# A change to a kernel

A Trainium2 kernel in raw Bass. Each change is traced through the code before it is run; then its result is given, and at the end why.

## The inputs

From the reference program:

~~~python
D_MODEL = 1024
BATCH = 1
SEQ = 256
DEPTH = 2
N_META = 16
DEEPNORM_ALPHA = (2 * DEPTH) ** 0.25
DEEPNORM_BETA = (8 * DEPTH) ** -0.25
LN_EPS = 1e-5
RG_WIDTH = 1344
RG_BLOCKS = 8
RG_BLOCK_W = RG_WIDTH // RG_BLOCKS
RG_CONV_W = 4
RG_C = 8.0
GLA_HEADS = 4
GLA_DK = D_MODEL // 2 // GLA_HEADS
GLA_DV = D_MODEL // GLA_HEADS
GLA_QK = GLA_HEADS * GLA_DK
GLA_VD = GLA_HEADS * GLA_DV
GLA_RANK = 16
GLA_TAU = 16.0
GLA_CHUNK = 64
GLA_PAD = (-N_META) % GLA_CHUNK
D_FF = 3584
N_EXPERTS = 8
TOP_K = 2
N_REC = (DEPTH + 1) // 2
N_GLA = DEPTH // 2
DEPTH_2 = 1
CHUNK = 64
Q_BLOCK = 128
EPS = 1e-6
MLA_HEADS = 8
MLA_NOPE = 64
MLA_ROPE = 32
MLA_QK = MLA_NOPE + MLA_ROPE
MLA_V = 64
MLA_Q_LORA = 384
MLA_KV_LORA = 256
ROPE_THETA = 10000.0
DIFF_HEADS = 4
DIFF_HEAD_DIM = 64
DIFF_V = 2 * DIFF_HEAD_DIM
REL_BUCKETS = 32
REL_MAX_DIST = 128
MIX_WIDTH = MLA_HEADS * MLA_V + DIFF_HEADS * DIFF_V
IN_WIDTH = sum(IN_WIDTHS)
IN_SPLITS = np.cumsum(IN_WIDTHS)[:-1].tolist()
N_GROUPS = 4
def setup_inputs(seed=0):
    out = dict(first_inputs(seed))
    for name, value in second_inputs(seed + 1).items():
        if name != "x":
            out[name + "_2"] = value
    return out
def setup_inputs(seed=0):
    import zlib
    import numpy as np
    out = dict(_drawn_inputs(seed))
    spreads = {}
    factors = {'rg_b_gates': 8.0,
     'gla_b_gate': 3.771,
     'gla_norm_g': 8.0,
     'b_ada_2': 2.726,
     'norm1_g_2': 6.603,
     'mla_cq_g_2': 8.0,
     'mla_ckv_g_2': 8.0,
     'mla_q_g_2': 8.0,
     'mla_k_g_2': 8.0,
     'diff_q_g_2': 8.0,
     'diff_k_g_2': 8.0,
     'lambda_q1_2': 8.0,
     'lambda_k1_2': 7.549,
     'lambda_q2_2': 8.0,
     'lambda_k2_2': 5.703,
     'diff_subln_g_2': 4.345,
     'norm2_g_2': 2.77,
     'b_rg_2': 7.099,
     'b_re_2': 8.0}
    for name, (base, spread) in spreads.items():
        noise = np.random.default_rng([zlib.crc32(name.encode()), seed]).standard_normal(out[name].shape)
        drawn = base * np.exp(spread * noise) if base else spread * noise
        out[name] = __import__('jax').numpy.asarray(drawn.astype(out[name].dtype))
    for name, factor in factors.items():
        out[name] = (out[name] * factor).astype(out[name].dtype)
    return out
~~~

## The kernel

This version passes the check below. Parts that the changes do not touch are left out, as marked.

~~~python
from contextlib import ExitStack
import math
import numpy as np
import concourse.bass as bass
from concourse import mybir
F32 = mybir.dt.float32
F32R = mybir.dt.float32r
I32 = mybir.dt.int32
U32 = mybir.dt.uint32
ALU = mybir.AluOpType
ACT = mybir.ActivationFunctionType
AX = mybir.AxisListType
# ... lines 13 to 15 left out
T = 272
CW = 2048
NRAW, NSPL = 4, 3
# ... lines 19 to 27 left out
TILES = [(2, 16, 0), (0, 128, 16), (1, 128, 144)]
XTILES = [(0, 128, 16), (1, 128, 144)]
QTILES = [(0, 128, 0), (1, 128, 128)]
C_ID, C_CM, C_SM, C_AM, C_IF, C_UP, C_IO, C_END = 0, 128, 256, 528, 912, 928, 1056, 1312
# ... lines 32 to 49 left out
    def up(self, *keys, by=1):
        self.n += by
        for key in keys:
            self.value[key] = self.n
        return by
    def label(self, key):
        self.value[key] = self.n
    def at(self, *key):
        return 1 if Sig.counting else self.value[key]
# ... lines 59 to 64 left out
    def take(self, e, *key):
        while self.back[self.turn] is None:
            self.turn = (self.turn + 1) % 8
        i = self.turn
        self.turn = (i + 1) % 8
        for sig, *mark in self.back[i]:
            e.wait_ge(sig.s, sig.at(*mark))
        self.back[i] = None
        assert not Sig.counting or key not in self.of, key
        self.of[key] = i
        return self.ps[i]
    def give(self, key, *backs):
        self.back[self.of[key]] = backs
# ... lines 78 to 89 left out
    def __init__(self, raw, hi, lo, pe, name=""):
        self.raw, self.hi, self.lo, self.pe, self.name = raw, hi, lo, pe, name
        self.chunks, self.split, self.index, self.stop, self.kept = [], [], {}, None, set()
    def add(self, key, rows, n, pieces, split=True, zero=False, keep=False):
# ... lines 94 to 101 left out
        for sig in (*self.raw, *((self.hi, self.lo) if self.hi is not None else ())):
            sig.n = 0
def build(nc, d, out):
    ctx = ExitStack()
    sem = lambda name: ctx.enter_context(nc.semaphore(name))
    sb = lambda name, shape, dt=F32: ctx.enter_context(nc.sbuf_tensor(name, shape, dt))
    pe, act, dve, pool = (Sig(sem(f"s_{n}_done")) for n in ("pe", "act", "dve", "pool"))
    bank = Banks([ctx.enter_context(nc.psum_tensor(f"ps{i}", [128, 512], F32)) for i in range(8)])
    landed = {n: Sig(sem(f"s_{n}_in")) for n in (
        "ident", "x", "vec", "row", "cst", "ln0", "ln1", "ln2", "ln3", "rw1", "rw2", "wgu", "bgr", "ngb", "pos0", "pos1",
        "posr", "relb", "small", "br", "out")}
    M = Stream([Sig(sem(f"s_raw{i}_in")) for i in range(NRAW)], Sig(sem("s_hi")), Sig(sem("s_lo")), pe)
    cst = sb("cst", [128, C_END])
    with ExitStack() as own:
        right = lambda name, shape, dt=F32: own.enter_context(nc.sbuf_tensor(name, shape, dt, side="right"))
        xh = right("xh", [128, 8, T], F32R)
        xl = right("xl", [128, 8, T], F32R)
# ... lines 119 to 123 left out
    right = lambda name, shape, dt=F32: ctx.enter_context(nc.sbuf_tensor(name, shape, dt, side="right"))
# ... lines 125 to 132 left out
    rs = sb("rs", [128, 2, 32])
    rtmp = sb("rtmp", [128, 32])
    rwr = sb("rwr", [128, 8, 32])
    rwh = sb("rwh", [128, 8, 32], F32R)
    rwl = sb("rwl", [128, 8, 32], F32R)
# ... lines 138 to 144 left out
    row1 = sb("row1", [128, 512])
    flags = sb("flags", [128, 2], I32)
    idn = cst[:, C_ID:C_ID + 128]
# ... lines 148 to 154 left out
    def plan_ada(n):
        for _ in range(n):
            j = next(n_ada)
            M.add(("ada", j), 128, CW, by_rows(w_ada, 256 * j, 8, 256), split=False)
# ... lines 159 to 175 left out
    for j in range(14):
        M.add(("ffn", "g", j), 128, CW, by_rows(d["ffn_w_in"][0], 256 * j, 8, 256))
        M.add(("ffn", "u", j), 128, CW, by_rows(d["ffn_w_in"][0], 3584 + 256 * j, 8, 256))
        if j == 0:
            plan_ada(2)
        elif j in FFN_ADA:
            plan_ada(1)
    for j in range(14):
        M.add(("ffn", "d", j), 128, CW, by_blocks(d["ffn_w_out"][0], j, 128), keep=True)
    plan_ada(3)
# ... lines 186 to 195 stand in the diff
            M.add((nm, j), 128, CW, by_rows(w_gl, o + 256 * j, 8, 256))
    for j in range(4):
        plan_ada((3, 1, 0, 0)[j])
        M.add(("go", j), 128, CW, by_blocks(d["gla_w_out"][0], j, 128))
    plan_ada(3)
# ... lines 201 to 260 left out
    main.pe, main.act, main.dve, main.S, main.bank = pe, act, dve, R1, bank
    second = Main()
    second.pe, second.act, second.dve, second.S, second.bank = pe, act, dve, R2, bank
    ROUNDS1, ROUNDS2 = ("m1b", "m1c", "m1d"), ("m2b", "m2c", "m2d")
    again1, again2 = Again("m1", NRING1, plan_first, ROUNDS1), Again("m2", NRING, plan_pairs, ROUNDS2)
    at = [0]
# ... lines 267 to 271 left out
    def ph(name, shape, dt=F32):
        return phase_ctx[0].enter_context(nc.sbuf_tensor(f"{name}_{at[0]}", shape, dt))
# ... lines 274 to 282 left out
    I = ph("I", [112, 12, T])
# ... lines 284 to 290 left out
    ngb = ph("ngb", [128, 1024])
# ... lines 292 to 299 left out
    kot = ph("kot", [128, 3, 512])
    vt = ph("vt", [128, 3, 1024])
    rt = ph("rt", [128, 2, 1024])
# ... lines 303 to 330 left out
# ... lines 331 to 336 stand in the diff
# ... lines 337 to 357 left out
    w2 = dict(hh=ph("hh", [128, 2, 8, 128], F32R), hl=ph("hl", [128, 2, 8, 128], F32R), ah=ph("ah", [128, 2, 4, 128]),
              sg=ph("sg", [128, 2, 512]), sel=ph("sel", [128, 2, 2, 128], F32R), selT=ph("selT", [128, 3, 2, 128], F32R),
# ... lines 360 to 366 stand in the diff
    phase_ctx[0].close()
    def mm3(e, o, lh, ll, rh, rl, start, stop):
        e.matmul(o, lh, rh, start=start, stop=False)
        e.matmul(o, lh, rl, start=False, stop=False)
        return e.matmul(o, ll, rh, start=False, stop=stop)
    def weights(e, S, key):
        i = S.index[key]
        _, rows, n, _, s, _ = S.chunks[i]
# ... lines 375 to 377 left out
        e.wait_ge(S.lo.s, S.lo.at(s))
# ... lines 379 to 381 left out
    def split_hi(e, S, s):
        if s >= (len(S.split) if S.stop is None else S.stop):
            return
        i = S.split[s]
        _, rows, n, _, _, _ = S.chunks[i]
        e.wait_ge(S.raw[i % NRAW].s, S.raw[i % NRAW].at(i))
        if s >= NSPL:
            e.wait_ge(S.pe.s, S.pe.at("used", S.split[s - NSPL]))
        e.activation(whi[0:rows, s % NSPL, 0:n], raw[0:rows, i % NRAW, 0:n], ACT.Copy).then_inc(S.hi.s, S.hi.up((s,)))
    def split_lo(e, S, s):
        if s >= (len(S.split) if S.stop is None else S.stop):
            return
        i = S.split[s]
        _, rows, n, _, _, _ = S.chunks[i]
        e.wait_ge(S.hi.s, S.hi.at(s))
        e.tensor_tensor(wlo[0:rows, s % NSPL, 0:n], raw[0:rows, i % NRAW, 0:n], whi[0:rows, s % NSPL, 0:n].bitcast(F32),
                        ALU.subtract).then_inc(S.lo.s, S.lo.up((s,)))
    def load_chunks(e, S, first, last):
        for i in range(first, last):
            _, rows, n, pieces, s, zero = S.chunks[i]
# ... lines 402 to 420 left out
    def act_turn(e, key, tiles, nk, hi, gain=None, shift=None, tmp=None):
        c0, c1 = min(c for _, _, c in tiles), max(c + n for _, n, c in tiles)
        for k in range(nk):
            p, o = bank(key, k)[:, c0:c1], hi[:, k, c0:c1]
            if shift is not None:
                x = tmp[:, k % 2, 0:c1 - c0]
                if k % 2:
                    e.wait_ge(pe.s, pe.at(key, "T", k))
                    if k >= 2:
                        e.wait_ge(dve.s, dve.at(key, "lo", k - 2))
                    e.activation(x, p, ACT.Identity, bias=shift(k), scale=gain(k)).then_inc(act.s, act.up())
                    e.wait_ge(act.s, act.n)
                else:
                    e.wait_ge(dve.s, dve.at(key, "x", k))
                e.activation(o, x, ACT.Copy).then_inc(act.s, act.up((key, "hi", k)))
                continue
            e.wait_ge(pe.s, pe.at(key, "T", k))
            if gain is not None and gain(k) is not None:
                e.activation(o, p, ACT.Copy, scale=gain(k)).then_inc(act.s, act.up((key, "hi", k)))
            else:
                e.activation(o, p, ACT.Copy).then_inc(act.s, act.up((key, "hi", k)))
    def dve_turn(e, key, tiles, nk, hi, lo, gain=None, shift=None, tmp=None):
        c0, c1 = min(c for _, _, c in tiles), max(c + n for _, n, c in tiles)
        for k in range(nk):
            p, oh, ol = bank(key, k)[:, c0:c1], hi[:, k, c0:c1], lo[:, k, c0:c1]
            x = p
            if shift is not None:
                x = tmp[:, k % 2, 0:c1 - c0]
                if k % 2 == 0:
                    e.wait_ge(pe.s, pe.at(key, "T", k))
                    if k >= 2:
                        e.wait_ge(dve.s, dve.at(key, "lo", k - 2))
                    e.tensor_scalar(x, p, gain(k), shift(k), ALU.mult, ALU.add).then_inc(dve.s, dve.up((key, "x", k)))
            e.wait_ge(act.s, act.at(key, "hi", k))
            if shift is None and gain is not None and gain(k) is not None:
                e.scalar_tensor_tensor(ol, p, gain(k), oh.bitcast(F32), ALU.mult, ALU.subtract).then_inc(dve.s, dve.up((key, "lo", k)))
            else:
                e.tensor_tensor(ol, x, oh.bitcast(F32), ALU.subtract).then_inc(dve.s, dve.up((key, "lo", k)))
# ... lines 459 to 464 left out
        for _ in range(3):
# ... lines 466 to 472 left out
        for key in keys:
# ... lines 474 to 478 left out
    def pe_modulation(e, j0, n):
# ... lines 480 to 501 left out
    def act_modulation(e, j0, n):
        def columns(j):
            e.wait_ge(pe.s, pe.at("adac", j))
            for i in range(2):
                ins = e.activation(modc[:, 2 * j + i:2 * j + i + 1], bank("adac", j)[:, i:i + 1], ACT.Identity,
                                   bias=colA[:, 64 + 2 * j + i:65 + 2 * j + i])
                ins.then_inc(act.s, act.up(("ada_col", j)))
        for j in range(j0, j0 + n):
            e.wait_ge(pe.s, pe.at("ada", j))
            if j >= 2:
                e.wait_ge(pe.s, pe.at("adac", j - 2))
            e.activation(ada_row[j % 2], bank("ada", j)[:, 0:256], ACT.Copy).then_inc(act.s, act.up(("ada_row", j)))
            if j:
                columns(j - 1)
        if j0 + n == 24:
            columns(23)
# ... lines 518 to 524 left out
    rows = lambda t: 16 if t == 2 else 128
    def dve_ln(e, key, tiles, ready, s, n_split, sums=True):
# ... lines 527 to 539 left out
        for t, n, _ in tiles:
# ... lines 541 to 543 left out
        for t, n, _ in tiles:
# ... lines 545 to 550 left out
        for _ in range(n_split):
            split_lo(e, M, s)
            s += 1
        for t, n, _ in tiles:
# ... lines 555 to 558 left out
    def act_ln(e, key):
        e.wait_ge(dve.s, dve.at(key, "stat"))
        e.activation(h[:, 0, :], h[:, 0, :], ACT.Identity, bias=rs[:, 0, 0:1], scale=rs[:, 1, 0:1]).then_inc(act.s, act.up((key, "norm")))
    def pool_ln(e, i, *after):
        sig = landed[f"ln{i}"]
# ... lines 564 to 567 left out
    def dve_ln_finish(e, key, i, tiles):
        e.wait_ge(landed[f"ln{i}"].s, landed[f"ln{i}"].at("all"))
        for t, n, _ in tiles:
            a = h[0:n, t, :]
            e.tensor_tensor(a, a, lng[0:n, :], ALU.mult).then_inc(dve.s, dve.up())
        e.wait_ge(dve.s, dve.n)
        for t, n, _ in tiles:
            a = h[0:n, t, :]
            e.tensor_tensor(a, a, lnb[0:n, :], ALU.add).then_inc(dve.s, dve.up((key, "full")))
# ... lines 577 to 590 left out
    def pool_setup(e):
        sig = landed["vec"]
        for o, n, s in ((0, 4, d["rg_conv_w"][0]), (4, 1, d["rg_conv_b"]), (5, 2, d["rg_b_gates"][0]), (7, 1, d["rg_lambda"])):
            e.dma_start(vec[o:o + n, :], s).then_inc(sig.s, sig.up(("all",), by=16))
        sig = landed["row"]
# ... lines 596 to 615 left out
    def pe_setup(e):
        e.wait_ge(landed["ident"].s, landed["ident"].at("all"))
        e.wait_ge(landed["x"].s, landed["x"].at("all"))
        pe_turn(e, "x0", src_h, TILES, 8)
    def pe_vectors(e):
        e.wait_ge(landed["vec"].s, landed["vec"].at("all"))
# ... lines 622 to 627 left out
        e.wait_ge(landed["row"].s, landed["row"].at("all"))
        e.transpose(p[:, 0:128], rowA, idn)
# ... lines 630 to 638 stand in the diff
        e.activation(sp[:, 0, :], sp[:, 0, :], ACT.Exp, scale=-1.0).then_inc(act.s, act.up(("elam",)))
        e.wait_ge(dve.s, dve.at("col"))
        e.activation(silp[:, :, 0:1], silc.unsqueeze(2), ACT.Silu).then_inc(act.s, act.up(("silc",)))
# ... lines 642 to 650 stand in the diff
        e.tensor_copy(colA[:, :], bank("col")[:, 0:128]).then_inc(dve.s, dve.up())
# ... lines 652 to 690 left out
    def pe_rg(e):
# ... lines 692 to 707 left out
        for j in range(6):
# ... lines 709 to 717 left out
            ins.then_inc(pe.s, pe.up(("ro",), used(M, ("ro", j))))
# ... lines 719 to 724 left out
        e.wait_ge(act.s, act.at("ln0", "norm"))
        e.wait_ge(dve.s, dve.at("ln0", "norm"))
        pe_turn(e, "x1", src_h, TILES, 8)
        pe.label(("end_rg",))
    def act_rg(e):
        s = NSPL
        def behind(m):
# ... lines 732 to 738 stand in the diff
# ... lines 739 to 741 left out
            e.activation(X1[:, m, 3:275], p, ACT.Copy).then_inc(act.s, act.up())
            e.activation(X2[:, m, :], p, ACT.Identity, bias=vT[:, m, 4:5], scale=vT[:, m, 3:4]).then_inc(act.s, act.up(("conv", m)))
# ... lines 744 to 751 stand in the diff
# ... lines 752 to 754 left out
            split_hi(e, M, s)
# ... lines 756 to 773 left out
        def behind_y(m):
            e.wait_ge(dve.s, dve.at("ym", m))
            e.activation(xch[:, m, :], I[:, m, :], ACT.Copy).then_inc(act.s, act.up(("yh", m)))
        for m in range(12):
            if m in (7, 9, 11):
                split_hi(e, M, s)
# ... lines 780 to 783 left out
# ... lines 784 to 800 stand in the diff
    def dve_rg(e):
        s = NSPL
        def behind(m):
# ... lines 804 to 810 stand in the diff
# ... lines 811 to 815 left out
# ... lines 816 to 822 stand in the diff
# ... lines 823 to 856 left out
# ... lines 857 to 863 stand in the diff
    def pool_ffn_before(e):
        pool_ln(e, 0, (pe, "end_rg"), (act, "end_rg"), (dve, "end_rg"))
    def pe_ffn(e):
        e.wait_ge(landed["cst"].s, landed["cst"].at("all"))
        for j in range(14):
            for nm in "gu":
                wh, wl = (w.rearrange("p (k n) -> p k n", k=8) for w in weights(e, M, ("ffn", nm, j)))
                for i in range(2):
                    p = bank.take(e, "f" + nm, 2 * j + i)[:, 0:T]
                    for k in range(8):
                        if j == 0 and nm == "g" and i == 0:
                            e.wait_ge(dve.s, dve.at("x1", "lo", k))
                        ins = mm3(e, p, wh[:, k, 128 * i:128 * i + 128], wl[:, k, 128 * i:128 * i + 128], xh[:, k, :], xl[:, k, :],
# ... lines 877 to 879 left out
            if j in FFN_ADA:
# ... lines 881 to 891 stand in the diff
                                  wh[:, i, 512 * q:512 * q + 512], wl[:, i, 512 * q:512 * q + 512], f == 0, f == 27)
            ins = pe_meta_rows(e, front, ("ffn", "d", j), [(fam[:, f, :], f == 0, f == 27) for f in (2 * j, 2 * j + 1)])
            ins.then_inc(pe.s, pe.up(("fd",), used(M, ("ffn", "d", j))))
        for t, q in acc:
            bank.give(("ln1", t, q), (dve, "ln1", "sum"))
        bank.give(("ln1", 2), (dve, "ln1", "sum"))
        pe_modulation(e, 7, 5)
        e.wait_ge(act.s, act.at("ln1", "norm"))
        e.wait_ge(dve.s, dve.at("ln1", "norm"))
        pe_turn(e, "x2", src_h, TILES, 8)
        pe.label(("end_ffn",))
    def act_ffn(e, s):
        e.wait_ge(pe.s, pe.at("end_rg"))
        e.wait_ge(dve.s, dve.at("end_rg"))
        for j in range(14):
# ... lines 907 to 909 left out
            for f in (2 * j, 2 * j + 1):
                g = fsg[:, f % 4, :]
                e.wait_ge(pe.s, pe.at("fg", f))
                if f >= 4:
                    e.wait_ge(dve.s, dve.at("fa", f - 4))
                e.activation(g, bank("fg", f)[:, 0:T], ACT.Silu).then_inc(act.s, act.up(("fg", f)))
                e.wait_ge(dve.s, dve.at("fu", f))
                e.activation(fah[:, f, :], g, ACT.Copy).then_inc(act.s, act.up(("fa", f)))
            if j in FFN_ADA:
                act_modulation(e, 4 + FFN_ADA.index(j), 1)
        for j in range(12):
# ... lines 921 to 929 stand in the diff
    def dve_ffn(e, s):
        e.wait_ge(pe.s, pe.at("end_rg"))
        e.wait_ge(act.s, act.at("end_rg"))
        for j in range(14):
            for _ in range(2):
                split_lo(e, M, s)
                s += 1
            for f in (2 * j, 2 * j + 1):
# ... lines 938 to 941 left out
                e.wait_ge(act.s, act.at("fa", f))
                e.tensor_tensor(fal[:, f, :], g, fah[:, f, :].bitcast(F32), ALU.subtract).then_inc(dve.s, dve.up())
                e.tensor_copy(fam[:, f, :], g[:, 0:32]).then_inc(dve.s, dve.up(("fa", f)))
            if j == 0:
                dve_ln_finish(e, "ln0", 0, TILES)
                dve.label(("ln0", "full"))
# ... lines 948 to 954 stand in the diff
# ... lines 955 to 957 left out
    def router_load(e, sig, *srcs):
        o = 0
        for s, m in srcs:
            e.dma_start(rwr[:, :, o:o + m], s.rearrange("(k p) n -> p k n", p=128)).then_inc(sig.s, sig.up(("all",), by=16))
            o += m
    def act_router_split(e, sig, n, key):
        e.wait_ge(sig.s, sig.at("all"))
        e.activation(rwh[:, :, 0:n], rwr[:, :, 0:n], ACT.Copy).then_inc(act.s, act.up((key,)))
# ... lines 966 to 977 left out
    def pe_chan(e, key, j, first=None):
        wh, wl = (w.rearrange("p (k n) -> p k n", k=8) for w in weights(e, M, (key, j)))
        for i in range(2):
            m = 2 * j + i
            p = bank.take(e, key, m)[:, 0:T]
            for k in range(8):
                ins = mm3(e, p, wh[:, k, 128 * i:128 * i + 128], wl[:, k, 128 * i:128 * i + 128], xh[:, k, :], xl[:, k, :], k == 0, k == 7)
            ins.then_inc(pe.s, pe.up((key, m), used(M, (key, j))) if i else pe.up((key, m)))
            bank.give((key, m), (dve, key, m))
    def pe_tokm(e, key, j, tiles, n, tx=None):
        wh, wl = (w.rearrange("p (k n) -> p k n", k=8) for w in weights(e, M, (key, j)))
        for t, nt, cc in tiles:
            p = bank.take(e, key, j, t)[0:nt, 0:n]
            for k in range(8):
                if tx is not None and t == tiles[0][0]:
                    e.wait_ge(dve.s, dve.at(tx, "lo", k))
                ins = mm3(e, p, xh[:, k, cc:cc + nt], xl[:, k, cc:cc + nt], wh[:, k, :], wl[:, k, :], k == 0, k == 7)
            ins.then_inc(pe.s, pe.up((key, j, t), used(M, (key, j))))
            bank.give((key, j, t), (act, key, j, t))
    def pe_rows_out(e, key, acc, tiles, tx, between=(None,) * 4):
        for j in range(4):
# ... lines 999 to 1001 left out
            for i in range(2):
                k = 2 * j + i
                e.wait_ge(dve.s, dve.at(tx, "lo", k))
# ... lines 1005 to 1011 left out
    def pe_gla(e):
        wh, wl = (w.rearrange("p (k n) -> p k n", k=8) for w in weights(e, M, ("gz", 0)))
        p = bank.take(e, "gz")[0:16, 0:T]
        for k in range(8):
            e.wait_ge(dve.s, dve.at("x2", "lo", k))
# ... lines 1017 to 1023 stand in the diff
        bank.give(("bg",), (dve, "bgT"))
        e.wait_ge(act.s, act.at("zT"))
        e.wait_ge(landed["wgu"].s, landed["wgu"].at("all"))
        for hh in range(4):
# ... lines 1028 to 1038 stand in the diff
            for hh in range(4):
                ins = e.transpose(p[0:n, 128 * hh:128 * hh + 128], E4[:, hh, cc:cc + n], idn)
            ins.then_inc(pe.s, pe.up(("ko", t)))
            bank.give(("ko", t), (act, "ko", t))
        e.wait_ge(dve.s, dve.at("gq", 3))
        for t, n, cc in XTILES:
            p = bank.take(e, "sc", t)
            for hh in range(4):
# ... lines 1047 to 1053 stand in the diff
        e.wait_ge(act.s, act.at("gv", 3, 1))
        e.wait_ge(act.s, act.at("ko", 1))
# ... lines 1056 to 1065 left out
        for t, n, cc in XTILES:
# ... lines 1067 to 1083 left out
        pe_modulation(e, 21, 3)
        e.wait_ge(act.s, act.at("ln2", "norm"))
        e.wait_ge(dve.s, dve.at("ln2", "norm"))
        pe_turn(e, "x4", src_h, QTILES, 8)
        pe.label(("end_gla",))
# ... lines 1089 to 1102 stand in the diff
        e.activation(fl(E3), fl(bb), ACT.Exp, scale=1.0 / 16).then_inc(act.s, act.up(("E3",)))
        e.wait_ge(dve.s, dve.at("dec2"))
        e.activation(fl(E4), fl(lg), ACT.Exp, scale=1.0 / 16).then_inc(act.s, act.up(("E4",)))
# ... lines 1106 to 1117 stand in the diff
                        s += 1
                    e.wait_ge(pe.s, pe.at(key, j, t))
                    e.activation(dst[0:n, t, 256 * j:256 * j + 256], bank(key, j, t)[0:n, 0:256], f).then_inc(act.s, act.up((key, j, t)))
        act_router_split(e, landed["rw1"], 8, "rw1")
        act_modulation(e, 17, 4)
        for _ in range(2):
# ... lines 1124 to 1130 left out
        for _ in range(2):
            split_hi(e, M, s)
            s += 1
        act_ln(e, "ln2")
        act_turn(e, "x4", QTILES, 8, xh, ln_gain(16), ln_shift(16), ln_tmp)
        act.label(("end_gla",))
        return s
    def dve_gla(e, s):
# ... lines 1139 to 1148 stand in the diff
        for hh in range(4):
# ... lines 1150 to 1156 left out
        for hh in range(4):
            e.tensor_tensor_scan(bb[:, hh, :], cst[:, C_SM:C_SM + T], lg[:, hh, :], 0.0, ALU.mult, ALU.add).then_inc(dve.s, dve.up())
        e.wait_ge(dve.s, dve.n)
        for hh in range(4):
# ... lines 1161 to 1165 left out
        for hh in range(4):
            bx = bb[:, hh, 16:272].rearrange("p (c s) -> p c s", s=64)
            dx = lg[:, hh, 16:272].rearrange("p (c s) -> p c s", s=64)
            e.tensor_tensor(dx, bx[:, :, 63:64].to_broadcast([128, 4, 64]), bx, ALU.subtract).then_inc(dve.s, dve.up())
# ... lines 1170 to 1175 stand in the diff
            for m in (2 * j, 2 * j + 1):
                p = bank("gk", m)[:, 0:T]
                e.wait_ge(pe.s, pe.at("gk", m))
                e.tensor_tensor(E2[:, m, :], p, E2[:, m, :], ALU.mult).then_inc(dve.s, dve.up())
                e.wait_ge(act.s, act.at("E4"))
                e.tensor_tensor(E4[:, m, :], p, E4[:, m, :], ALU.mult).then_inc(dve.s, dve.up(("gk", m)))
        e.wait_ge(dve.s, dve.at("decs"))
        for j in range(2):
            split_lo(e, M, s)
            s += 1
            for m in (2 * j, 2 * j + 1):
                p, f = bank("gq", m)[:, 0:T], 128.0 ** -0.5
# ... lines 1188 to 1193 stand in the diff
            for hh in range(4):
                e.copy_predicated(sc[:, t, 128 * hh:128 * hh + 128], cst[:, C_CM:C_CM + 128].bitcast(U32),
                                  bank("sc", t)[:, 128 * hh:128 * hh + 128]).then_inc(dve.s, dve.up(("sc", t)))
        for j in range(6):
            split_lo(e, M, s)
            s += 1
        dve_router_split(e, 8, "rw1")
        for ch in range(4):
            for pr in range(2):
# ... lines 1203 to 1205 left out
                for hh in (2 * pr, 2 * pr + 1):
                    o, a = Sst[:, ch, 256 * hh:256 * hh + 256], bank("kv", ch, pr)[:, 256 * (hh % 2):256 * (hh % 2) + 256]
                    if ch == 0:
                        e.tensor_copy(o, a).then_inc(dve.s, dve.up(("S", ch, pr)))
# ... lines 1210 to 1215 stand in the diff
                e.bn_stats(st[:, 4 * t + hh, 0, :], bank("o", t, hh // 2)[:, 256 * (hh % 2):256 * (hh % 2) + 256]).then_inc(dve.s, dve.up())
                e.wait_ge(dve.s, dve.n)
                e.bn_aggr(mv8[:, 4 * t + hh, :], st[:, 4 * t + hh, 0:1, :]).then_inc(dve.s, dve.up())
# ... lines 1219 to 1228 stand in the diff
                k = 4 * t + hh
                e.tensor_scalar(on[:, t, 256 * hh:256 * hh + 256], bank("o", t, hh // 2)[:, 256 * (hh % 2):256 * (hh % 2) + 256],
                                mv8[:, k, 0:1], rs[:, 1, k:k + 1], ALU.subtract, ALU.mult).then_inc(dve.s, dve.up(("on", t, hh // 2)))
            e.wait_ge(dve.s, dve.n)
            e.tensor_tensor(on[:, t, :], on[:, t, :], rt[:, t, :], ALU.mult).then_inc(dve.s, dve.up(("og",)))
        for _ in range(2):
            split_lo(e, M, s)
# ... lines 1236 to 1248 left out
        up = cst[:, C_UP:C_UP + 128]
# ... lines 1250 to 1263 left out
        for sig in (C.pe, C.act, C.dve):
# ... lines 1265 to 1267 left out
    def ring_slots(nm, last, more, end):
        split = [i for i in range(last - NRAW, last) if M.chunks[i][4] is not None]
# ... lines 1270 to 1275 left out
        for i, (_, _, _, pieces, _, _) in enumerate(C.S.chunks):
# ... lines 1277 to 1286 left out
        for i, ((key, x, _, _, _, u), _, _, pieces, _, _) in enumerate(C.S.chunks):
# ... lines 1288 to 1312 left out
        key, rank, back, number, many = (srt[:, i, :] for i in range(5))
# ... lines 1314 to 1351 left out
    def pe_first(e, C, key, w, extra=None):
# ... lines 1353 to 1487 left out
    def act_first(e, C, key, w, extra=None):
# ... lines 1489 to 1556 left out
    def dve_first(e, C, key, w, r, extra=None):
# ... lines 1558 to 1579 left out
        def up(x):
            step = 0
            for gi, (o, n) in enumerate(GROUPS):
                for nm in "gu":
                    for j in range(n // 256):
                        step += 1
                        if step == 2 and x:
                            gather_out(x - 1)
                        if extra is not None:
                            extra(e, x, step)
                e.wait_ge(C.pe.s, C.pe.at(key, "u", x, gi))
                for b in range(n // 512):
                    g = w["sgm"][:, b, :]
                    e.wait_ge(C.act.s, C.act.at(key, "silu", x, gi, b))
                    e.tensor_tensor(g, g, bk(key, "u", x, gi, b)[:, :], ALU.mult).then_inc(C.dve.s, C.dve.up((key, "mul", x, gi, b)))
                g = w["sgo"][:, 0:n // 4]
                e.wait_ge(C.act.s, C.act.at(key, "siluo", x, gi))
                e.tensor_tensor(g, g, bk(key, "uo", x, gi)[:, 0:n // 4], ALU.mult).then_inc(C.dve.s, C.dve.up((key, "mulo", x, gi)))
            choose(x + 2)
# ... lines 1599 to 1614 left out
    def first_again(e, engine):
# ... lines 1616 to 1618 left out
        with e.If(e.value_load(flags[0:1, 0:1], min_val=0, max_val=1) != 0):
            if engine == "sp":
                load_first(e, C, False)
            for r, key in enumerate(ROUNDS1):
# ... lines 1623 to 1628 left out
                elif engine == "dve":
                    if r:
                        e.wait_ge(C.dve.s, C.dve.n)
# ... lines 1632 to 1655 stand in the diff
        for t in range(2):
            m8, L = gw[:, t, 40:48], gw[:, t, lo:lo + n]
# ... lines 1658 to 1685 left out
    bcast = lambda nm: d[nm].partition_broadcast(128)
    def pe_route1(e):
        pe_router(e, "m1", 8, "rw1", "x4")
        e.wait_ge(dve.s, dve.at("m1", "one"))
        e.wait_ge(dve.s, dve.at("m1", "masks"))
        pe_moe_ranks(e, main, w1["one"], 8)
        e.wait_ge(dve.s, dve.at("places"))
        e.wait_ge(dve.s, dve.at("m1", "hl"))
# ... lines 1694 to 1699 stand in the diff
    def dve_route1(e):
# ... lines 1701 to 1703 left out
        e.memset(w1["one"][:, :], 1.0).then_inc(dve.s, dve.up(("m1", "one")))
        e.wait_ge(pe.s, pe.at("m1", "logits"))
        e.tensor_copy(gw[:, :, 0:8], logits("m1", 8)).then_inc(dve.s, dve.up(("m1", "logits")))
# ... lines 1707 to 1712 left out
    def pool_route1(e):
# ... lines 1714 to 1716 left out
        for t in range(2):
            sig = landed[f"pos{t}"]
# ... lines 1719 to 1729 left out
        for dst, src in ((i2, pkb), (j2, pi)):
# ... lines 1731 to 1743 left out
        for i, (_, bk) in enumerate(STEPS):
# ... lines 1745 to 1750 left out
        for hh in range(4):
# ... lines 1752 to 1762 left out
    def pe_pairs(e, C, key, w, extra=None):
# ... lines 1764 to 1856 left out
    def act_pairs(e, C, key, w, extra=None):
# ... lines 1858 to 1880 left out
        def up(x):
            for step in range(1, 5):
                if step == 1 and x + 1 < NP:
                    choose_sel(x + 1)
                if step == 2:
                    e.wait_ge(C.pe.s, C.pe.at(key, "g", x))
                    if x >= 2:
                        e.wait_ge(C.pe.s, C.pe.at(key, "turn", x - 2))
                    e.activation(w["sg"][:, x % 2, :], bk(key, "g", x)[:, :], ACT.Silu).then_inc(C.act.s, C.act.up((key, "silu", x)))
                if step in (2, 3) and x + 1 < NP:
                    part(x + 1, step - 2)
                if extra is not None:
                    extra(e, x, step)
# ... lines 1894 to 1912 left out
    def dve_pairs(e, C, key, w, r, extra=None):
# ... lines 1914 to 1924 left out
        def up(x):
            for step in range(1, 5):
                if step == 4:
                    g = w["sg"][:, x % 2, :]
                    e.wait_ge(C.act.s, C.act.at(key, "silu", x))
                    e.wait_ge(C.pe.s, C.pe.at(key, "u", x))
                    e.tensor_tensor(g, g, bk(key, "u", x)[:, :], ALU.mult).then_inc(C.dve.s, C.dve.up((key, "mul", x)))
                if extra is not None:
                    extra(e, x, step)
            choose(x + 2)
# ... lines 1935 to 2002 left out
    def pool_mid(e):
        pool_ln(e, 3, (dve, "dl"), (pool, "bias"))
        sig = landed["small"]
        for o, n, s in ((0, 32, d["mla_q_g_2"][:, 64:96]), (32, 32, d["mla_k_g_2"][:, 64:96]), (64, 64, d["lambda_q1_2"]),
# ... lines 2007 to 2012 stand in the diff
# ... lines 2013 to 2018 left out
        e.activation(hn[:, 0, :], h[:, 0, :], ACT.Copy, scale=rs[:, 1, 0:1]).then_inc(act.s, act.up((key, "hn")))
# ... lines 2020 to 2025 left out
    def act_tokm(e, key, j, tiles, s, dst, f=ACT.Copy):
        for t, n, _ in tiles:
# ... lines 2028 to 2218 left out
        for t, _, cc in QTILES:
# ... lines 2220 to 2385 left out
        for cc in (c1, c2, 2 * math.pi - c1 - c2):
# ... lines 2387 to 2525 left out
    hh2, hl2 = (lambda t: w2["hh"][:, t]), (lambda t: w2["hl"][:, t])
    hn_cols = lambda t: hn[:, t, :].rearrange("p (j k) -> p k j", k=8)
    groups = cst[:, C_IO:C_IO + 4].unsqueeze(2).to_broadcast([128, 4, 4])
# ... lines 2529 to 2537 stand in the diff
        e.wait_ge(dve.s, dve.at("m2", "one"))
        e.wait_ge(dve.s, dve.at("m2", "masks"))
        pe_moe_ranks(e, main, w2["one"], 16)
        e.wait_ge(dve.s, dve.at("m2", "gates"))
        e.wait_ge(dve.s, dve.at("m2", "hl"))
# ... lines 2543 to 2549 stand in the diff
                act.s, act.up(("group",)))
        act_top2(e, "m2")
    def dve_route2(e):
        e.wait_ge(pe.s, pe.at("end_mid"))
        e.wait_ge(act.s, act.at("end_mid"))
# ... lines 2555 to 2561 stand in the diff
            dve.s, dve.up(("m2", "logits")))
# ... lines 2563 to 2583 left out
        dve_top2(e, "m2", 20, 16)
# ... lines 2585 to 2590 stand in the diff
        for t in range(2):
# ... lines 2592 to 2595 left out
    def sp_out(e):
        sig = landed["out"]
        for t in range(2):
            e.wait_ge(dve.s, dve.at("result", t))
            e.dma_start(out[0, 128 * t:128 * t + 128, :], h[:, t, :]).then_inc(sig.s, sig.up(("all",), by=16))
        e.wait_ge(sig.s, sig.at("all"))
# ... lines 2602 to 2625 left out
        M.stop = first_split
# ... lines 2627 to 2634 left out
        M.stop = len(M.split)
# ... lines 2636 to 2641 left out
        M.stop = first_split
# ... lines 2643 to 2650 left out
        M.stop = len(M.split)
# ... lines 2652 to 2673 left out
    for sig in (pe, act, dve, pool, *landed.values()):
        sig.n = 0
# ... lines 2676 to 2722 left out
~~~

## The check

Each version is built for the chip and then run in the instruction-level simulator with its race detector on. The run must end, and the outputs must be finite and agree with the reference within bounds. A version can fail by a data race, a semaphore race, a deadlock, NaN or inf, wrong values, a read of memory that it has not written, or a refusal by the build. The simulator fills memory that was never written with NaN and refuses most reads of bytes that still belong to an earlier tile. The race detector takes semaphore waits and drains, with what follows from them, as order. Queue order serves between TensorE's matmuls and transposes, except in the row-tile case below; on another engine it does not order a compute instruction's write after an earlier compute instruction's read, whatever the distance. It also counts as data races, when nothing orders them, two engines on one PSUM bank and 32-partition quadrant, reads included; two matmuls from different row tiles of one tiling mode into one bank and quadrant; and two Pool instructions in which different Q7 cores both read or both write the same 16 partitions, the cores being counted from each operand's start partition. A wait on an engine's compute instruction covers its earlier compute instructions. Most reads of SBUF or PSUM bytes last written under another tensor's name are refused, padding included.

## Change 1, to the kernel above

~~~diff
--- before.py
+++ after.py
@@ -186,10 +186,12 @@
     M.add(("gz", 0), 128, 128, by_rows(w_gl, 3072, 8, 16))
     plan_ada(1)
     M.add(("gk", 0), 128, CW, by_rows(w_gl, 512, 8, 256))
-    plan_ada(5)
+    plan_ada(1)
     M.add(("gk", 1), 128, CW, by_rows(w_gl, 768, 8, 256))
+    plan_ada(2)
     for j in range(2):
         M.add(("gq", j), 128, CW, by_rows(w_gl, 256 * j, 8, 256))
+        plan_ada(2 - 2 * j)
     plan_ada(1)
     for nm, o in (("gv", 1024), ("gr", 2048)):
         for j in range(4):
@@ -331,6 +333,7 @@
     phase()
     hn = sb("hn", [128, 2, 1024])
     vg = sb("vg", [128, 8, 2])
+    br = sb("br", [128, 20])
     pj = ph("pj", [128, 2, 2208])
     sq = ph("sq", [128, 1536])
     qq = ph("qq", [128, 2, 768])
@@ -360,7 +363,6 @@
               gs=ph("gs", [128, 3]), yh=ph("yh", [128, 1024], F32R), yl=ph("yl", [128, 1024], F32R), y=ph("y", [128, 2, 1024]),
               rk=ph("rk", [128, 2, 16]), one=ph("one", [128, 128]), cnt=ph("cnt", [128, 2]))
     more = ph("more", [128, 2, CW])
-    br = ph("br", [128, 20])
     g2t = lnt[:, 0:1024]
     big = ph("big", [128, 2, 24])
     gm = ph("gm", [128, 2, 16], I32)
@@ -630,9 +632,10 @@
         e.transpose(p[:, 128:146], rowB, cst[0:18, C_ID:C_ID + 18]).then_inc(pe.s, pe.up(("col",)))
         bank.give(("col",), (dve, "col"))
     def act_setup(e):
-        for s in range(NSPL):
+        split_hi(e, M, 0)
+        act_turn(e, "x0", TILES, 8, xh)
+        for s in range(1, NSPL):
             split_hi(e, M, s)
-        act_turn(e, "x0", TILES, 8, xh)
         e.wait_ge(dve.s, dve.at("vT"))
         e.activation(sp[:, 0, :], lam, ACT.Abs).then_inc(act.s, act.up())
         e.wait_ge(act.s, act.n)
@@ -642,9 +645,10 @@
     def dve_setup(e):
         e.memset(rowB, 0.0).then_inc(dve.s, dve.up(("rowB",)))
         e.memset(silp[:, :, :], 0.0).then_inc(dve.s, dve.up())
-        for s in range(NSPL):
+        split_lo(e, M, 0)
+        dve_turn(e, "x0", TILES, 8, xh, xl)
+        for s in range(1, NSPL):
             split_lo(e, M, s)
-        dve_turn(e, "x0", TILES, 8, xh, xl)
         e.wait_ge(pe.s, pe.at("vec"))
         e.tensor_copy(vT[:, :, :], bank("vec")[0:112, 0:96].rearrange("p (c n) -> p c n", n=8)).then_inc(dve.s, dve.up(("vT",)))
         e.wait_ge(pe.s, pe.at("col"))
@@ -732,7 +736,7 @@
             e.wait_ge(dve.s, dve.at("conv", m))
             e.activation(xch[:, m, :], X2[:, m, :], ACT.Copy).then_inc(act.s, act.up(("xc", m)))
         for m in range(12):
-            if m in (1, 3, 5, 7, 10):
+            if m in (1, 3, 5, 7, 10, 11):
                 split_hi(e, M, s)
                 s += 1
             p = bank("xr", m)[0:112, 0:T]
@@ -744,8 +748,6 @@
             if m:
                 behind(m - 1)
         behind(11)
-        split_hi(e, M, s)
-        s += 1
         for j in range(4):
             for m in range(3 * j, 3 * j + 3):
                 for g in range(2):
@@ -784,17 +786,17 @@
             if m:
                 behind_y(m - 1)
         behind_y(11)
-        for j in range(3):
+        for j in range(2):
             split_hi(e, M, s)
             s += 1
         act_modulation(e, 0, 2)
-        for _ in range(2):
+        for _ in range(3):
             split_hi(e, M, s)
             s += 1
         act_modulation(e, 2, 2)
+        act_ln(e, "ln0")
         split_hi(e, M, s)
         s += 1
-        act_ln(e, "ln0")
         act_turn(e, "x1", TILES, 8, xh, ln_gain(0), ln_shift(0), ln_tmp)
         act.label(("end_rg",))
         return s
@@ -804,7 +806,7 @@
             e.wait_ge(act.s, act.at("xc", m))
             e.tensor_tensor(xcl[:, m, :], X2[:, m, :], xch[:, m, :].bitcast(F32), ALU.subtract).then_inc(dve.s, dve.up(("xc", m)))
         for m in range(12):
-            if m in (1, 3, 5, 7, 10):
+            if m in (1, 3, 5, 7, 10, 11):
                 split_lo(e, M, s)
                 s += 1
             e.wait_ge(act.s, act.at("conv", m))
@@ -816,7 +818,7 @@
             if m:
                 behind(m - 1)
         behind(11)
-        for _ in range(5):
+        for _ in range(4):
             split_lo(e, M, s)
             s += 1
         def scan(j):
@@ -857,7 +859,9 @@
         for j in range(5):
             split_lo(e, M, s)
             s += 1
-        s = dve_ln(e, "ln0", TILES, ("ro",), s, 1)
+        dve_ln(e, "ln0", TILES, ("ro",), s, 0)
+        split_lo(e, M, s)
+        s += 1
         dve_turn(e, "x1", TILES, 8, xh, xl, ln_gain(0), ln_shift(0), ln_tmp)
         dve.label(("end_rg",))
         return s
@@ -881,11 +885,11 @@
                 pe_modulation(e, 4 + FFN_ADA.index(j), 1)
         acc = {(t, q): bank.take(e, "ln1", t, q) for t, _, _ in XTILES for q in range(2)}
         front = bank.take(e, "ln1", 2)
-        e.wait_ge(dve.s, dve.at("fa", 27))
         for j in range(14):
             wh, wl = (w.rearrange("p (i n) -> p i n", i=2) for w in weights(e, M, ("ffn", "d", j)))
             for i in range(2):
                 f = 2 * j + i
+                e.wait_ge(dve.s, dve.at("fa", f))
                 for t, n, cc in XTILES:
                     for q in range(2):
                         mm3(e, acc[t, q][0:n, :], fah[:, f, cc:cc + n], fal[:, f, cc:cc + n],
@@ -921,9 +925,9 @@
             split_hi(e, M, s)
             s += 1
         act_modulation(e, 7, 5)
+        act_ln(e, "ln1")
         split_hi(e, M, s)
         s += 1
-        act_ln(e, "ln1")
         act_turn(e, "x2", TILES, 8, xh, ln_gain(8), ln_shift(8), ln_tmp)
         act.label(("end_ffn",))
         return s
@@ -948,7 +952,9 @@
         for j in range(12):
             split_lo(e, M, s)
             s += 1
-        s = dve_ln(e, "ln1", TILES, ("fd",), s, 1)
+        dve_ln(e, "ln1", TILES, ("fd",), s, 0)
+        split_lo(e, M, s)
+        s += 1
         dve_turn(e, "x2", TILES, 8, xh, xl, ln_gain(8), ln_shift(8), ln_tmp)
         dve.label(("end_ffn",))
         return s
@@ -1017,7 +1023,6 @@
             ins = mm3(e, p, wh[:, k, :], wl[:, k, :], xh[:, k, :], xl[:, k, :], k == 0, k == 7)
         ins.then_inc(pe.s, pe.up(("gz",), used(M, ("gz", 0))))
         bank.give(("gz",), (act, "zT"))
-        pe_modulation(e, 12, 4)
         p = bank.take(e, "bg")
         e.wait_ge(landed["bgr"].s, landed["bgr"].at("all"))
         e.transpose(p[:, 0:4], bgr[:, :], cst[0:4, C_ID:C_ID + 4]).then_inc(pe.s, pe.up(("bg",)))
@@ -1028,11 +1033,15 @@
             p = bank.take(e, "lg", hh)
             e.matmul(p[:, 0:T], wgu[:, 128 * hh:128 * hh + 128], zT[:, :], start=True, stop=True).then_inc(pe.s, pe.up(("lg", hh)))
             bank.give(("lg", hh), (dve, "lg", hh))
+        pe_chan(e, "gk", 0)
+        pe_modulation(e, 12, 2)
+        pe_chan(e, "gk", 1)
+        pe_chan(e, "gq", 0)
+        pe_modulation(e, 14, 2)
+        pe_chan(e, "gq", 1)
+        pe_modulation(e, 16, 1)
         for j in range(2):
-            pe_chan(e, "gk", j)
-        for j in range(2):
-            pe_chan(e, "gq", j)
-        pe_modulation(e, 16, 1)
+            pe_tokm(e, "gv", j, TILES, 256)
         e.wait_ge(dve.s, dve.at("gk", 3))
         for t, n, cc in TILES:
             p = bank.take(e, "ko", t)
@@ -1047,7 +1056,7 @@
                 ins = e.matmul(p[:, 128 * hh:128 * hh + 128], E2[:, hh, cc:cc + 128], E1[:, hh, cc:cc + 128], start=True, stop=True)
             ins.then_inc(pe.s, pe.up(("sc", t)))
             bank.give(("sc", t), (dve, "sc", t))
-        for j in range(4):
+        for j in range(2, 4):
             pe_tokm(e, "gv", j, TILES, 256)
         for j in range(4):
             pe_tokm(e, "gr", j, XTILES, 256)
@@ -1089,14 +1098,15 @@
     def act_gla(e, s):
         e.wait_ge(pe.s, pe.at("gz"))
         e.activation(zT[:, :], bank("gz")[0:16, 0:T], ACT.Copy).then_inc(act.s, act.up(("zT",)))
-        act_modulation(e, 12, 4)
-        for _ in range(2):
-            split_hi(e, M, s)
-            s += 1
+        split_hi(e, M, s)
+        s += 1
         e.wait_ge(dve.s, dve.at("E1"))
         e.activation(fl(E1), fl(E1), ACT.Exp).then_inc(act.s, act.up())
         e.wait_ge(act.s, act.n)
         e.activation(fl(E1), fl(E1), ACT.Ln, bias=1.0).then_inc(act.s, act.up(("ln1p",)))
+        act_modulation(e, 12, 2)
+        split_hi(e, M, s)
+        s += 1
         e.wait_ge(dve.s, dve.at("dec"))
         e.activation(fl(E1), fl(lg), ACT.Exp, scale=1.0 / 16).then_inc(act.s, act.up(("E1",)))
         e.activation(fl(E2), fl(lg), ACT.Exp, scale=-1.0 / 16).then_inc(act.s, act.up(("E2",)))
@@ -1106,12 +1116,14 @@
         for j in range(4):
             split_hi(e, M, s)
             s += 1
+            if j == 0:
+                act_modulation(e, 14, 2)
         act_modulation(e, 16, 1)
-        for t, n, cc in TILES:
-            e.wait_ge(pe.s, pe.at("ko", t))
-            e.activation(kot[0:n, t, :], bank("ko", t)[0:n, :], ACT.Copy).then_inc(act.s, act.up(("ko", t)))
         for key, tiles, dst, f in (("gv", TILES, vt, ACT.Copy), ("gr", XTILES, rt, ACT.Silu)):
             for j in range(4):
+                for t, n, cc in TILES if (key, j) == ("gv", 2) else ():
+                    e.wait_ge(pe.s, pe.at("ko", t))
+                    e.activation(kot[0:n, t, :], bank("ko", t)[0:n, :], ACT.Copy).then_inc(act.s, act.up(("ko", t)))
                 for t, n, _ in tiles:
                     if t == tiles[-1][0] and (key, j) not in (("gr", 2), ("gr", 3)):
                         split_hi(e, M, s)
@@ -1139,10 +1151,8 @@
         e.wait_ge(pe.s, pe.at("end_ffn"))
         e.wait_ge(act.s, act.at("end_ffn"))
         e.memset(sc[:, :, :], 0.0).then_inc(dve.s, dve.up(("zero",)))
-        dve_ln_finish(e, "ln1", 1, XTILES)
-        for _ in range(2):
-            split_lo(e, M, s)
-            s += 1
+        split_lo(e, M, s)
+        s += 1
         e.wait_ge(pe.s, pe.at("bg"))
         e.tensor_copy(bgT[:, :], bank("bg")[:, 0:4]).then_inc(dve.s, dve.up(("bgT",)))
         e.wait_ge(dve.s, dve.n)
@@ -1170,6 +1180,8 @@
             e.tensor_tensor(lg[:, hh, 0:16], bb[:, hh, 15:16].to_broadcast([128, 16]), bb[:, hh, 0:16], ALU.subtract).then_inc(
                 dve.s, dve.up(("dec2",)))
         e.tensor_copy(decs, E3[:, :, 16:272].rearrange("p h (c s) -> p h c s", s=64)[:, :, :, 63]).then_inc(dve.s, dve.up(("decs",)))
+        split_lo(e, M, s)
+        s += 1
         for j in range(2):
             split_lo(e, M, s)
             s += 1
@@ -1188,6 +1200,7 @@
                 e.wait_ge(pe.s, pe.at("gq", m))
                 e.scalar_tensor_tensor(E1[:, m, :], p, f, E1[:, m, :], ALU.mult, ALU.mult).then_inc(dve.s, dve.up())
                 e.scalar_tensor_tensor(E3[:, m, :], p, f, E3[:, m, :], ALU.mult, ALU.mult).then_inc(dve.s, dve.up(("gq", m)))
+        dve_ln_finish(e, "ln1", 1, XTILES)
         e.wait_ge(dve.s, dve.at("zero"))
         for t, n, cc in XTILES:
             e.wait_ge(pe.s, pe.at("sc", t))
@@ -1210,6 +1223,10 @@
                     else:
                         e.scalar_tensor_tensor(o, Sst[:, ch - 1, 256 * hh:256 * hh + 256], decs[:, hh, ch - 1:ch], a,
                                                ALU.mult, ALU.add).then_inc(dve.s, dve.up(("S", ch, pr)))
+        e.wait_ge(act.s, act.at("gr", 3, 1))
+        e.wait_ge(landed["ngb"].s, landed["ngb"].at("all"))
+        for t in range(2):
+            e.tensor_tensor(rt[:, t, :], rt[:, t, :], ngb[:, :], ALU.mult).then_inc(dve.s, dve.up())
         for t in range(2):
             for hh in range(4):
                 e.wait_ge(pe.s, pe.at("o", t, hh | 1))
@@ -1219,10 +1236,6 @@
         e.wait_ge(dve.s, dve.n)
         e.tensor_scalar(rs[:, 0, 0:8], mv8[:, :, 1], LN_EPS, None, ALU.add).then_inc(dve.s, dve.up())
         dve_rsqrt(e, rs[:, 1, 0:8], rs[:, 0, 0:8], rtmp[:, 0:8])
-        e.wait_ge(act.s, act.at("gr", 3, 1))
-        e.wait_ge(landed["ngb"].s, landed["ngb"].at("all"))
-        for t in range(2):
-            e.tensor_tensor(rt[:, t, :], rt[:, t, :], ngb[:, :], ALU.mult).then_inc(dve.s, dve.up())
         e.wait_ge(dve.s, dve.n)
         for t in range(2):
             for hh in range(4):
@@ -1632,24 +1645,30 @@
                     dve_first(e, C, key, w1, r + 1)
                     C.dve.label(("end",))
             wait_every(e, C, "end")
-    def act_moe_parts(e, key, hh, src):
-        for t in range(2):
+    def act_moe_parts(e, key, hh, src, ts=(0, 1)):
+        for t in ts:
             e.activation(hh(t), src(t), ACT.Copy).then_inc(act.s, act.up((key, "hh", t)))
-    def dve_moe_parts(e, key, hh, hl, src):
-        for t in range(2):
+    def dve_moe_parts(e, key, hh, hl, src, ts=(0, 1)):
+        for t in ts:
             e.wait_ge(act.s, act.at(key, "hh", t))
             e.tensor_tensor(hl(t), src(t), hh(t).bitcast(F32), ALU.subtract).then_inc(dve.s, dve.up((key, "hl")))
     def pe_router(e, key, n, split, tx):
+        p = bank.take(e, key, "rows")
+        e.wait_ge(dve.s, dve.at(split))
+        for k in range(8):
+            e.wait_ge(dve.s, dve.at(tx, "lo", k))
+            ins = mm3(e, p[0:n, 0:256], rwh[:, k, 0:n], rwl[:, k, 0:n], xh[:, k, 0:256], xl[:, k, 0:256], k == 0, k == 7)
+        ins.then_inc(pe.s, pe.up((key, "rows")))
+        bank.give((key, "rows"), (act, key, "rows"))
         p = bank.take(e, key, "logits")
-        e.wait_ge(dve.s, dve.at(split))
-        for t, _, cc in QTILES:
-            for k in range(8):
-                if t == 0:
-                    e.wait_ge(dve.s, dve.at(tx, "lo", k))
-                ins = mm3(e, p[:, 32 * t:32 * t + n], xh[:, k, cc:cc + 128], xl[:, k, cc:cc + 128], rwh[:, k, 0:n], rwl[:, k, 0:n],
-                          k == 0, k == 7)
+        e.wait_ge(act.s, act.at(key, "rows"))
+        for t in range(2):
+            ins = e.transpose(p[:, 32 * t:32 * t + n], row1[0:n, 128 * t:128 * t + 128], idn[0:n, 0:n])
         ins.then_inc(pe.s, pe.up((key, "logits")))
         bank.give((key, "logits"), (dve, key, "logits"))
+    def act_router(e, key, n):
+        e.wait_ge(pe.s, pe.at(key, "rows"))
+        e.activation(row1[0:n, 0:256], bank(key, "rows")[0:n, 0:256], ACT.Copy).then_inc(act.s, act.up((key, "rows")))
     logits = lambda key, n: bank(key, "logits")[:, 0:64].rearrange("p (t n) -> p t n", t=2)[:, :, 0:n]
     tw = gw[:, :, 48:64]
     def dve_top2(e, key, lo, n):
@@ -1694,6 +1713,7 @@
     def act_route1(e):
         e.wait_ge(pe.s, pe.at("end_gla"))
         e.wait_ge(dve.s, dve.at("end_gla"))
+        act_router(e, "m1", 8)
         act_top2(e, "m1")
         e.wait_ge(dve.s, dve.at("ln2", "full"))
         act_moe_parts(e, "m1", lambda t: w1["hh"][:, t, :], lambda t: h[:, t, :])
@@ -2007,6 +2027,9 @@
                         (128, 64, d["lambda_k1_2"]), (192, 64, d["lambda_q2_2"]), (256, 64, d["lambda_k2_2"])):
             e.dma_start(gbr2[:, o:o + n], s.partition_broadcast(128)).then_inc(sig.s, sig.up(("all",), by=16))
         router_load(e, landed["rw2"], (d["w_rg_2"][0], 4), (d["w_re_2"][0], 16))
+        sig = landed["br"]
+        e.dma_start(br[:, 0:4], bcast("b_rg_2")).then_inc(sig.s, sig.up(by=16))
+        e.dma_start(br[:, 4:20], bcast("b_re_2")).then_inc(sig.s, sig.up(("all",), by=16))
         e.wait_ge(pe.s, pe.at("values", 3))
         pool_diagonals(e, "g2", modc[:, 40:48])
     def act_mean_sq(e, key):
@@ -2529,9 +2552,6 @@
     def pool_route2(e):
         for s in (pe, act, dve):
             e.wait_ge(s.s, s.at("end_mid"))
-        sig = landed["br"]
-        e.dma_start(br[:, 0:4], bcast("b_rg_2")).then_inc(sig.s, sig.up(by=16))
-        e.dma_start(br[:, 4:20], bcast("b_re_2")).then_inc(sig.s, sig.up(("all",), by=16))
         pool.label(("round_m2",))
     def pe_route2(e):
         pe_router(e, "m2", 20, "rw2", "x7")
@@ -2543,7 +2563,9 @@
     def act_route2(e):
         e.wait_ge(pe.s, pe.at("end_mid"))
         e.wait_ge(dve.s, dve.at("end_mid"))
-        act_moe_parts(e, "m2", hh2, hn_cols)
+        act_moe_parts(e, "m2", hh2, hn_cols, (0,))
+        act_router(e, "m2", 20)
+        act_moe_parts(e, "m2", hh2, hn_cols, (1,))
         e.wait_ge(dve.s, dve.at("group"))
         for t in range(2):
             e.activation(tw[:, t, 10:14], gw[:, t, 0:4], ACT.Exp, bias=tw[:, t, 9:10], accum_out=tw[:, t, 14:15]).then_inc(
@@ -2555,7 +2577,7 @@
         e.wait_ge(dve.s, dve.n)
         e.memset(big[:, :, :], -3.0e38).then_inc(dve.s, dve.up())
         e.memset(w2["one"][:, :], 1.0).then_inc(dve.s, dve.up(("m2", "one")))
-        dve_moe_parts(e, "m2", hh2, hl2, hn_cols)
+        dve_moe_parts(e, "m2", hh2, hl2, hn_cols, (0,))
         e.wait_ge(pe.s, pe.at("m2", "logits"))
         e.wait_ge(landed["br"].s, landed["br"].at("all"))
         e.tensor_tensor(gw[:, :, 0:20], logits("m2", 20), br[:, :].unsqueeze(1).to_broadcast([128, 2, 20]), ALU.add).then_inc(
@@ -2585,6 +2607,7 @@
         e.wait_ge(dve.s, dve.n)
         e.tensor_tensor(tw[:, :, 4:5], tw[:, :, 4:5], tw[:, :, 15:16], ALU.mult).then_inc(dve.s, dve.up())
         dve_top2_gates(e, "m2", 16)
+        dve_moe_parts(e, "m2", hh2, hl2, hn_cols, (1,))
         dve_moe_ranks(e, w2, 16, flags[:, 1:2], CAP)
         e.wait_ge(dve.s, dve.n)
     def dve_out(e):
~~~

### Trace

1. The diff, hunk by hunk.
- Plan: `plan_ada(5)` becomes 1, 2, then `2 - 2*j`. Touches the raw ring (NRAW 4) and ada order.
- `br` moves from a pairs-phase `ph` to `sb` beside `hn`, `vg`: 80 data bytes.
- Setup on ACT and DVE: split 0, then x0, then splits 1 and 2.
- RG: a split moves into m=11. ACT's tail becomes 2 splits, modulation (0,2), 3 splits, modulation (2,2), ln, split. DVE's ln split moves after ln.
- FFN: `fa` wait per f; the last split goes after ln on ACT and DVE.
- GLA PE: modulations 12..15 spread out, gv 0,1 before ko. ACT: matching splits and modulations, `kot` copies at gv 2. DVE: ln1 finish after gq, one split later, `rt*ngb` before the `o` statistics.
- Router: logits computed as n rows, copied to `row1`, transposed; new key "rows", new `act_router`.
- Route 2: `br` DMAs move to `pool_mid`; hh/hl parts run per t.

2. Does the ada total still match? Old: 1+5+1 = 7. New: 1+1+2+2+0+1 = 7, so later ada numbers stay. From modulations 12 to 23 used in GLA, the positions are 7,8,9 at 0..2, gz 3, ada10 4, gk0 5, ada11 6, gk1 7, ada12 8, ada13 9, gq0 10, ada14 11, ada15 12, gq1 13, ada16 14, gv0 15. This counts back from 24: 14 planned in GLA, three after the FFN down chunks.

3. Setup. PE's x0 transposes wait only for ident and x. `split_hi(e, M, 0)` waits for raw 0, and s<3 needs no PE use. Nothing waits for splits 1 and 2 before x0. No cycle.

4. RG xr loop. s starts at 3: m=1 gives 3, m=3 gives 4, m=10 gives 7, m=11 gives 8. Split 8 waits `used` of split chunk 5. If that is the last of six xr chunks (the plan is left out), PE finishes it after m=11's matmuls. Those need no conv 11 from ACT. DVE's lo 8 at m=11 waits hi 8, issued before ACT's conv 11. ACT's `behind(10)` waits DVE conv 10, already done in DVE's previous trip. DVE then does 4 and ACT 4 in the gate loop: counts agree.

5. RG tail. ACT now does two splits before `act_modulation(e, 0, 2)`. If PE ran ada 0 only after ro 5, the ro 5 split behind that modulation would close a cycle. PE's modulation calls lie in left-out lines 709-717 or 719-724, so the position is not decided by print. ACT's separate (0,2) and (2,2) calls fit a PE call inside the ro loop. This stays an open risk.

6. LN reorder. ACT: `act_ln` waits DVE "stat", then hi. DVE: stats and norm, then lo, which waits hi. The DVE norm no longer meets a wait on that hi, and ACT's ln needs only statistics. PE waits for both norms, and neither needs PE past the modulation ahead of that wait. Passing `n_split=0` and then `s += 1` leaves s one further, as before.

7. FFN down: f=0 waits `fa` 0, f=14 `fa` 14, f=27 `fa` 27. The label sits on the `fam` copy, after `fal`, and DVE waited ACT's `fa` for `fah`. All three operands are covered, `fam` for 2j and 2j+1 too.

8. GLA first half. Entering, gz and gk0 are taken as split; ring counts suggest it. ACT: zT, hi gk1, Exp/Ln, modulation 12,13, hi gq0. Does ada12 land? Position 8 needs ada10 used, true since modulation 7..11. Position 9 needs gk0 lo, done. Position 10 needs ada11 used. PE does gk0 before modulation 12, needing only banks whose readers are DVE's x2 lo, bgT or lg, or ACT. DVE reaches E1 with one split, gk1, whose hi precedes ACT's E1 wait.

9. GLA middle. DVE after `decs`: lo gq0; trip j=0 lo gq1, gk 0,1; trip j=1 lo gv0, gk 2,3. ACT: hi gq1, modulation 14,15, hi gv0, gv1, gv2. So gk 2,3 wait behind modulation 15. Can PE reach ada15 with those banks held? With two banks per modulation (body left out): gz 0, bg 1, lg 2-5, gk 0,1 at 6,7, modulations 12,13 at 0-3, gk 2,3 at 4,5, gq 0,1 at 6,7, modulations 14,15 at 0-3. Banks 6,7 need DVE gk 0,1, which need gq1 hi, issued before modulation 14. Only afterwards do gq 2,3 ask for banks 4,5. ada14 needs gk1 lo; ada15 needs ada12 used; gq1 needs ada13 used. It drains.

10. GLA end. gv2's split slot needs `used` gq1: PE runs gq1 after DVE gk 2,3, fine. PE: ada16, gv 0, gv 1, ko, sc, gv 2, gv 3. ACT: 16, gv 0,1, ko 2/0/1, gv 2. ACT's split at gv 0's last tile is gv3 and needs gv0 used; at gv 1 it is gr0 and needs gv1 used. The orders agree. PE's wait on `ko` 1 follows the last tile. DVE has 1+1+2+2+6 = 12 splits against the former 2+2+2+6; ACT likewise.

11. DVE moves. ln1 finish rewrites `h` after PE's x2 reads, closed by `pe.at("end_ffn")`. A Pool wait on ("ln1","full") may exist in left-out lines; it harms only if it precedes the wgu or bgr loads. `rt*ngb` keeps its waits on gr 3,1 and ngb, and `e.wait_ge(dve.s, dve.n)` follows before `on*rt`. gr does not depend on the `o` statistics.

12. Router. Rows: lhsT `[128, n]`, moving `[128, 256]`, output n×256 fp32, 1 KiB in one bank. The product terms are the same three. Each k waits `lo` k; columns 0:256 are what QTILES cover. ACT copies `row1[0:n, 0:256]`; PE waits it, then transposes into `p[:, 32*t:32*t+n]` with an n×n identity, fp32 to fp32. DVE reads exactly 0:n and 32:32+n. The PSUM page of the Trainium skill says transposes packed into one bank are fine, since nothing accumulates. The bank backs are ACT for rows and DVE for logits. Earlier `row1` users are unseen, but ACT has waited end_gla or end_mid on PE and DVE.

13. Route 2. ACT: hh 0, router, hh 1. DVE: hl 0, logits, gates, hl 1, ranks. PE: router, ranks, then waits hl, whose label is now after t=1. hh 1 needs only PE rows. No cycle, and PE still sees both parts.

14. `br`. Two DMAs of 16 each; the "all" label is at 32, and DVE waits it. It is allocated outside the phases, so later phases do not overlay it. Its bytes belonged to the previous phase; Pool is already past "bias" and waits dve "dl". The exact closing wait is in left-out lines. Growth is small.

15. Weighing. No printed cycle, race or wrong index was found. The riskiest new access is PE reading `row1` just written by ACT, closed by `e.wait_ge(act.s, act.at(key, "rows"))`. The riskiest order is ro 5 behind modulation 0, not visible. The forecast is a pass, with deadlock as the leading alternative.

Verdict before the run: it passes the check (chance of passing: 73 in 100).

### Result

The version passed the check. It also gave the right result on a Trainium2 chip.

## Why change 1 passed

A near version failed with a data race:

~~~text
RaceCondition: Single-core race (core 0)
READ(rs) without proper synchronization with prior op WRITE(rs) which is DVE instruction #509, but this READ is only synchronized with DVE instructions through #508.
Prior Instruction I-34490 : DVE TensorScalarPtr wait:S[s_dve_done]>=430 out=[dt.float32@rs_set+32:[[64, 128], [1, 8]]] in=[dt.float32@rtmp_set:[[32, 128], [1, 8]], 1.5, dt.float32@rs_set+32:[[64, 128], [1, 8]]] op0=AluOpType.add reverse0=False op1=AluOpType.mult reverse1=False apply_transpose=False is_tensor_scalar_addr=False is_scalar_tensor_tensor=True is_tensor_tensor_scan=False negate_second_output=False  update:S[s_dve_done]++1
[cut]
~~~

From that version to this one:

~~~diff
--- before.py
+++ after.py
@@ -1237,4 +1237,5 @@
         e.tensor_scalar(rs[:, 0, 0:8], mv8[:, :, 1], LN_EPS, None, ALU.add).then_inc(dve.s, dve.up())
         dve_rsqrt(e, rs[:, 1, 0:8], rs[:, 0, 0:8], rtmp[:, 0:8])
+        e.wait_ge(dve.s, dve.n)
         for t in range(2):
             for hh in range(4):
~~~

The easiest place to break was the tail of `dve_gla`. `dve_rsqrt` writes `rs[:, 1, 0:8]`, and the next `tensor_scalar` calls read `rs[:, 1, k:k+1]` as a per-partition scalar. Before the change, the `rt` by `ngb` multiplies stood between them, followed by `e.wait_ge(dve.s, dve.n)`. The change lifts those multiplies above the statistics but keeps that wait, now directly after `dve_rsqrt`.

The near version lacks exactly this line. Its message names a write to `rs_set+32`, eight elements, with `rtmp_set` as input: a write by `dve_rsqrt` to `rs[:, 1, 0:8]`. It is DVE #509, while the read is synchronized only through #508. The reader is not named in the shown part; it is likely the first `tensor_scalar` on `on`.

The deciding rule is that DVE queue order does not make a read after a write safe. The race detector enforces it here, as the message shows, and the Trainium skill's VectorE page says the same from measurement: a `[P,1]` value used by the next op as its scalar operand was read stale. The near version on a chip is not run; this version gave the right result there. In the unchanged kernel the same wait, standing after the multiplies, protected the pair. The lifted `rt` writes are covered too, by this wait and by the later one before `on` is multiplied by `rt`.

The trace in hindsight. The forecast was right. Step 15 decided it, having found no cycle, race or wrong index, but the real danger was not examined: step 11 kept `e.wait_ge(dve.s, dve.n)` only for "before `on*rt`" and never named the `rs` scalar read that needs it first. Steps 4, 5, 8, 9 and 14 leaned on left-out plan, modulation or Pool lines; step 9 assumed "two banks per modulation". The completed run settles the doubt of step 5 about the ro split behind modulation 0, and step 11's possible Pool wait, as far as deadlock goes. The pass also leaves `br` in step 14 without a reported race or foreign read; which wait closes it stays unprinted.

To carry over. When independent VectorE work is lifted out from between a producer and a reader on the same engine, check that a semaphore wait that covers the producer's last write, or an explicit drain, still stands before the reader, above all for a `[P,1]` scalar operand.
